# Adaptive-norm transformer block: spatial-gated MLP, index-selected attention, feed-forward

A Trainium2 kernel in Tile, and a series of changes to it. Each change is traced through the code, then its result is given.

The kernel runs one transformer block on 512 tokens: modulated norm, a gated spatial MLP branch, attention over keys chosen by an indexer, a gated merge, a feed-forward part and a final norm. Weights and modulation pieces form one list, `stream`; `ensure` loads its entries ahead as `room` allows and hands them in list order to `prep`, weights being split into high and low parts so that `mm3` can form three products per term. Modulation pieces are accumulated on V by `mac`, and `sec_tasks` turns each finished half section into gate or norm columns. SBUF and PSUM tiles share slots by tag, most tags with a single slot, and a tile's slot is free again after its last access. Semaphores come from Tile, while `tc.manual_schedule()` leaves each engine's queue in the order in which the code is written.

## The inputs

The reference program's inputs, by name, type and shape:

~~~text
x: float32 [1, 512, 1024]
c: float32 [1, 1024]
positions: int32 [1, 512]
w_ada: float32 [1, 1024, 6144]
b_ada: float32 [1, 6144]
norm1_g: float32 [1, 1024]
w_in: float32 [1, 1024, 6216]
gmlp_ln_g: float32 [1, 1024]
gmlp_ln_b: float32 [1, 1024]
gmlp_w_s: float32 [1, 8, 128, 128]
gmlp_b_s: float32 [1, 8, 128]
idx_k_ln_g: float32 [1, 64]
idx_k_ln_b: float32 [1, 64]
w_proj_a: float32 [1, 1024, 1024]
w_proj_b: float32 [1, 1024, 1024]
w_out: float32 [1, 1024, 1024]
norm2_g: float32 [1, 1024]
w_ffn_in: float32 [1, 1024, 5632]
w_ffn_out: float32 [1, 2816, 1024]
final_norm_g: float32 [1024]
~~~

## The kernel

This version passes the check below. Parts that the changes do not touch are left out, as marked.

~~~python
import math
from collections import deque
from contextlib import ExitStack
import concourse.bass as bass
import concourse.tile as tile
from concourse import mybir
from concourse._compat import with_exitstack
F32 = mybir.dt.float32
F32R = mybir.dt.float32r
I32 = mybir.dt.int32
AF = mybir.ActivationFunctionType
OP = mybir.AluOpType
AX = mybir.AxisListType
S = 512
D = 1024
DFF = 2816
EPS = 1e-6
MAGIC = 12582912.0
TWO_PI = (6.28125, 0.0019350051879882812, 3.019813448190689e-07, 1.0253131677018246e-11)
FILL = -3.0e38
TAKEN = -3.39e38
NEG = -1e30
@with_exitstack
def block_kernel(ctx: ExitStack, tc: tile.TileContext, x, positions, w_ada, b_ada, w_in,
# ... lines 25 to 27 left out
    T, V, A, P, SY = nc.tensor, nc.vector, nc.scalar, nc.gpsimd, nc.sync
    ctx.enter_context(tc.manual_schedule())
    base = ctx.enter_context(tc.tile_pool(name="base", bufs=1))
    psum = ctx.enter_context(tc.tile_pool(name="psum", bufs=1, space=bass.MemoryType.PSUM))
# ... lines 32 to 34 left out
    def bank(k, name="bank"):
        return psum.tile([128, 512], F32, name=name, tag=f"b{k}", bufs=1)
    def f(ap):
        return ap.bitcast(F32)
    def rows_bcast(vec, n):
        return bass.AP(tensor=vec.tensor, offset=vec.offset, ap=[[0, 128], [1, n]])
    def mm3(o, wl, rl, start, stop, **kw):
        (wh, wlo), (rh, rlo) = wl, rl
        T.matmul(o, wh, rh, start=start, stop=False, **kw)
        T.matmul(o, wh, rlo, start=False, stop=False, **kw)
        T.matmul(o, wlo, rh, start=False, stop=stop, **kw)
    stream, wseq, chunk = [], [], {}
    st = dict(dma=0, prep=0)
    RAWB = 3
    mrot = [0]
    def add_w(src, kts, c0, n, lo=None, where=None):
        stream.append(dict(kind="w", src=src, kts=kts, c0=c0, n=n, lo=lo or V, where=where))
        wseq.append(len(stream) - 1)
        return len(stream) - 1
    def add_m(dma, fn, early=False, mid=True):
        stream.append(dict(kind="m", fn=fn, dma=dma, early=early, mid=mid and not early))
        return len(stream) - 1
    def issue(i):
        e = stream[i]
        if e["kind"] == "m" and e["early"]:
            k = mrot[0]
            mrot[0] += 1
            raw = s2pair(k % 8, F32).rearrange("p a n -> p (a n)")
        elif e["kind"] == "m" and e["mid"]:
            raw = mid.tile([128, 1024], F32, name="mraw", tag="A2", bufs=1)
        else:
            raw = base.tile([128, 1024], F32, name="raw", tag="raw", bufs=RAWB)
        e["raw"] = raw
        if e["kind"] == "m":
            e["dma"](raw)
            return
        k0, nk, n = e["kts"][0], len(e["kts"]), e["n"]
        src = e["src"][k0 * 128:(k0 + nk) * 128, :]
        e["view"] = lambda t: t[:, :nk * n].rearrange("p (j n) -> p j n", j=nk)
        v = e["view"](raw)
        o = 0
        for c0, cn in (e["c0"] if isinstance(e["c0"], tuple) else ((e["c0"], n),)):
            SY.dma_start(v[:, :, o:o + cn], src[:, c0:c0 + cn].rearrange("(j p) n -> p j n", p=128))
            o += cn
    def prep(i):
# ... lines 80 to 84 left out
        if e["where"] is None:
            hi = base.tile([128, 1024], F32R, name="hi", tag="hi", bufs=3)
            lo = base.tile([128, 1024], F32R, name="lo", tag="lo", bufs=3)
        else:
            t = ffn[0].tile([128, 2, 1024], F32R, name="wx", tag=e["where"], bufs=1)
# ... lines 90 to 93 left out
    def ensure(upto):
        upto = min(upto, len(stream) - 1)
        while True:
            while st["dma"] < len(stream) and room(st["dma"]):
                issue(st["dma"])
                st["dma"] += 1
            if st["prep"] > upto:
                break
            prep(st["prep"])
            st["prep"] += 1
    def room(i):
        e = stream[i]
        pend = stream[st["prep"]:i]
        if e["kind"] == "m" and e["early"]:
            return sum(p["kind"] == "m" for p in pend) < 8
        if e["kind"] == "m" and e["mid"]:
            return all(p["kind"] == "w" for p in pend) and len(pend) <= 1
        return sum(p["kind"] == "w" or not (p["early"] or p["mid"]) for p in pend) < RAWB
    def get(i, ahead=2):
        k = wseq.index(i)
        ensure(wseq[min(k + ahead, len(wseq) - 1)])
        return chunk[i]
    cols = base.tile([128, 59], F32, name="cols")
# ... lines 117 to 123 left out
    cst = base.tile([128, 256], F32, name="cst")
    ident, triu = cst[:, 0:128], cst[:, 128:256]
    mid_stack = ExitStack()
    mid = mid_stack.enter_context(tc.tile_pool(name="mid", bufs=1))
    ffn = []
    def s2pair(k, dt=F32R, name="s2"):
        return base.tile([128, 2, S], dt, name=f"{name}{k}", tag=f"S2_{k}", bufs=1)
    wa = w_ada.rearrange("(p j) n -> p j n", j=8)
    accw = mid.tile([128, 4, 2, 2, 128], F32, name="accw", tag="P0", bufs=1)
    def mac(o, w, j, first):
        if first:
            V.tensor_scalar(o, w, cs[:, j:j + 1], None, op0=OP.mult)
        else:
            V.scalar_tensor_tensor(o, w, cs[:, j:j + 1], o, op0=OP.mult, op1=OP.add)
    def mod_w(kt):
        ids = []
        for half in range(2):
            def dma(raw, half=half):
                v = raw.rearrange("p (j s n) -> p j s n", j=4, s=2)
                for s in range(2):
                    SY.dma_start(v[:, :, s, :], wa[:, half * 4:half * 4 + 4,
                                 s * D + kt * 128:s * D + (kt + 1) * 128])
            def fn(raw, half=half):
                v = raw.rearrange("p (j s n) -> p j s n", j=4, s=2)
                for j in range(4):
                    mac(accw[:, kt % 4, j % 2], v[:, j], half * 4 + j, half == 0 and j < 2)
            ids.append(add_m(dma, fn, True))
        return ids
    acc = {}
    def mod_sec(sec):
        for half in range(2):
            for q in range(4):
                def dma(raw, half=half, q=q):
                    v = raw.rearrange("p (j n) -> p j n", j=2)
                    SY.dma_start(v, wa[:, 2 * q:2 * q + 2, sec * D + half * 512:sec * D + (half + 1) * 512])
                def fn(raw, half=half, q=q):
                    if q == 0:
                        acc[sec, half] = base.tile([128, 512], F32, name="acc", tag="acc", bufs=2)
                    v = raw.rearrange("p (j n) -> p j n", j=2)
                    for j in range(2):
                        mac(acc[sec, half], v[:, j], 2 * q + j, q == 0 and j == 0)
                    if q == 3:
                        sec_done.append((sec, half, tick[0] + 1))
                yield dma, fn
    def group(src, c0, n=256, K=8, mods=None, pool=False, where=None, nm=1, mraw=True):
        ids = []
        for k0 in range(0, K, 4):
            ids.append(add_w(src, list(range(k0, min(K, k0 + 4))), c0, n,
                             P if pool == 2 or pool and k0 % 8 == 0 else V, where.pop(0) if where else None))
            for _ in range(nm):
                m = next(mods, None) if mods is not None else None
                if m is not None:
                    add_m(*m, mid=mods is mm_ and mraw)
        return ids
    W1M, W1 = [], []
    for kt in range(8):
        W1M.append(mod_w(kt))
        W1.append(add_w(w_in, [kt], ((3072, 256), (3584, 512)), 768, P))
    W_Q = [group(w_in, 2048 + 256 * g) for g in range(2)]
    W_VKI = [add_w(w_in, kts, ((3328, 256), (4096, 72)), 328) for kts in ([0, 1, 2], [3, 4, 5], [6, 7])]
    W_Q += [group(w_in, 2048 + 256 * g, pool=g > 2) for g in range(2, 4)]
    def mods_mid():
        for sec in (2, 3, 4):
            yield from mod_sec(sec)
    mm_ = mods_mid()
    W_AV = [group(w_in, 1024 + 256 * g, pool=True) for g in range(4)]
    W_AU = [group(w_in, 256 * g, pool=2) for g in range(4)]
    W_GA, W_PA = [], []
    for g in range(4):
        W_GA.append(group(w_in, 4168 + 256 * g, mods=mm_, pool=2))
        W_PA.append(group(w_pa, 256 * g, mods=mm_, pool=2))
    W_GB = [group(w_in, 5192 + 256 * g, pool=2, mods=mm_, mraw=False) for g in range(4)]
    W_PB = [group(w_pb, 256 * g, pool=True) for g in range(4)]
    W_O = []
    for n_, (g, k0) in enumerate(((0, 0), (1, 0), (2, 0), (0, 4), (1, 4), (2, 4), (3, 0), (3, 4))):
        W_O.append((g, add_w(w_o, list(range(k0, k0 + 4)), 256 * g, 256, P if n_ == 2 else V,
                             f"E{n_ - 3}" if n_ >= 3 else None)))
    mg = mod_sec(5)
    W_F = []
    for g in range(11):
        wh = ["E5", "E6", "E0", "E1"] if g == 0 else None
        mods = mg if g else None
        W_F.append((group(w_ffn_in, 256 * g, mods=mods, where=wh, pool=2 * (g == 0)),
                    group(w_ffn_in, DFF + 256 * g, mods=mods, where=wh, pool=2 * (g == 0))))
    W_FO = [group(w_ffn_out, 256 * g, K=22) for g in range(4)]
    assert next(mm_, None) is None and next(mg, None) is None
    sec_done = []
    tick = [0]
    xt = []
    for i in range(4):
        t = base.tile([128, D], F32, name=f"x{i}", tag=f"X{i}", bufs=1)
        SY.dma_start(t, x[i * 128:(i + 1) * 128, :])
        xt.append(t)
        if i == 0:
            SY.dma_start(cst[:, 0:128], consts[:, 0:128])
        if i in (0, 2):
            issue(st["dma"])
            st["dma"] += 1
    posi = mid.tile([128, 128], I32, name="posi", tag="A0", bufs=1)
    P.dma_start(posi, positions)
    sm = base.tile([128, 64], F32, name="sm")
    mhalf = base.tile([128, 8], F32, name="mhalf")
    ones = base.tile([128, 128], F32, name="ones")
    P.memset(mhalf, -0.5)
    P.memset(ones, 1.0)
    def t512(name, dt=F32):
        return base.tile([128, 512], dt, name=name, tag="t512", bufs=3)
    def rstd(dst, src, n, scale):
        P.tensor_scalar(dst, src, scale, EPS, op0=OP.mult, op1=OP.add)
        P.tensor_tensor(dst, dst, mhalf[:, :n], op=OP.pow)
    def split(hi, lo, src):
        A.activation(hi, src, AF.Copy)
        V.tensor_sub(lo, src, f(hi))
    R = mid.tile([128, 6, 128], F32, name="ropes", tag="A1", bufs=1)
    posf, ang, nh, nl, t0 = R[:, 0], R[:, 1], R[:, 2], R[:, 3], R[:, 4]
    chain = []
    ch = chain.append
    ch(lambda: V.tensor_copy(posf, posi))
    ch(lambda: V.tensor_scalar(ang, posf, freq, None, op0=OP.mult))
    ch(lambda: V.tensor_scalar(nl, ang, float(1.0 / (2 * math.pi)), MAGIC, op0=OP.mult, op1=OP.add))
    ch(lambda: V.tensor_scalar(nl, nl, -MAGIC, None, op0=OP.add))
    ch(lambda: V.tensor_scalar(nh, nl, MAGIC * 2048.0, None, op0=OP.add))
    ch(lambda: V.tensor_scalar(nh, nh, -MAGIC * 2048.0, None, op0=OP.add))
    ch(lambda: V.tensor_sub(nl, nl, nh))
    for pi, which in ((0, nh), (0, nl), (1, nh), (1, nl), (2, nh), (2, nl), (3, nh)):
        ch(lambda pi=pi, which=which: V.scalar_tensor_tensor(ang, which, -TWO_PI[pi], ang, op0=OP.mult, op1=OP.add))
    for cmp, sgn in ((OP.is_gt, -1.0), (OP.is_lt, 1.0)):
        ch(lambda cmp=cmp, sgn=sgn: V.tensor_scalar(t0, ang, -sgn * math.pi, sgn * 2 * math.pi, op0=cmp, op1=OP.mult))
        ch(lambda: V.tensor_add(ang, ang, t0))
    ch(lambda: V.tensor_scalar(ang, ang, 3.1415925, -3.1415925, op0=OP.min, op1=OP.max))
    ch(lambda: V.scalar_tensor_tensor(nl, ang, -1.0, ang, op0=OP.mult, op1=OP.max))
    ch(lambda: V.tensor_scalar(nl, nl, -1.0, math.pi / 2, op0=OP.mult, op1=OP.add))
    sn = mid.tile([128, 4, 128], F32, name="sn", tag="A2", bufs=1)
    tab = {"i": mid.tile([128, 2, S], F32, name="tab_i", tag="G2", bufs=1),
           "q": mid.tile([128, 2, S], F32, name="tab_q", tag="G3", bufs=1)}
    P.memset(tab["i"][:, 0], 1.0)
    P.memset(tab["i"][:, 1], 0.0)
    def sines():
        A.activation(sn[:, 0:3:2], nl[:, None, :].to_broadcast([128, 2, 128]), AF.Sin)
        A.activation(sn[:, 1], ang, AF.Sin, scale=-1.0)
        A.activation(sn[:, 3], ang, AF.Sin)
    def table_dma(b):
        o = slice(b * 128, (b + 1) * 128)
        for h in range(2):
            SY.dma_start(tab["q"][h * 16:(h + 1) * 16, :, o], sn[b * 32:b * 32 + 16, 2 * h:2 * h + 2, :])
            for q in range(2):
                SY.dma_start(tab["i"][q * 64 + h * 8:q * 64 + h * 8 + 8, :, o],
                            sn[b * 32:b * 32 + 16:2, 2 * h:2 * h + 2, :])
    def run_chain(n):
        for _ in range(n):
            if chain:
                chain.pop(0)()
    junk = mid.tile([128, D], F32, name="junk", tag="P1", bufs=1)
# ... lines 277 to 288 left out
    Gc = base.tile([128, 2, 16], F32, name="Gc")
    gate_b = {1: base.tile([128, D], F32, name="gate1b")}
    P.dma_start(gate_b[1], rows_bcast(b_ada[0, 2 * D:3 * D], D))
    def sec_tasks(flush=False):
        tick[0] += 1
        while sec_done:
            sec, half, t = sec_done[0]
            if t == tick[0] and not flush:
                break
            sec_done.pop(0)
            a = acc[sec, half]
            p = bank(mbank[0], "mod")
            if sec in (2, 5):
                T.matmul(p, ones, a, start=True, stop=True)
                d = gate_b[1 if sec == 2 else 2][:, half * 512:(half + 1) * 512]
                V.tensor_add(d, d, p)
                continue
            for k in range(4):
                T.transpose(p[:, k * 128:(k + 1) * 128], a[:, k * 128:(k + 1) * 128], ident)
            o = slice(half * 4, half * 4 + 4)
            if sec == 3:
                d = Gc[:, 1, 8 + half * 4:12 + half * 4]
                V.tensor_reduce(d, p.rearrange("p (k n) -> p k n", k=4), op=OP.add, axis=AX.X)
                V.tensor_add(d, d, bsh2[:, o])
            else:
                d = Gc[:, 1, half * 4:half * 4 + 4]
                V.tensor_reduce(d, p.rearrange("p (k n) -> p k n", k=4), op=OP.add, axis=AX.X)
                V.tensor_add(d, d, bsc2[:, o])
                V.tensor_mul(d, d, n2c[:, o])
    mbank = [7]
    hT = [(base.tile([128, S], F32R, name=f"h{kt}", tag=f"S1_{kt}", bufs=1),
           base.tile([128, S], F32R, name=f"hl{kt}", tag=f"S1_{8 + kt}", bufs=1)) for kt in range(8)]
    hfs = {}
    def stage_T(kt):
        pm = bank(7, "modT")
        for s in range(2):
            for e in range(2):
                T.transpose(pm[:, (2 * s + e) * 128:(2 * s + e + 1) * 128], accw[:, kt % 4, e, s], ident)
        pt = bank(6, "xT")
        for i in range(4):
            T.transpose(pt[:, i * 128:(i + 1) * 128], xt[i][:, kt * 128:(kt + 1) * 128], ident)
        return pt, pm
    def stage_E(kt, pt, pm):
        mc = base.tile([128, 2], F32, name="mc", tag="mc", bufs=2)
        V.tensor_reduce(mc, pm.rearrange("p (s n) -> p s n", s=2), op=OP.add, axis=AX.X)
        g, sh = Gc[:, 0, kt:kt + 1], Gc[:, 0, 8 + kt:9 + kt]
        V.scalar_tensor_tensor(g, mc[:, 1:2], bsc1[:, kt:kt + 1], n1c[:, kt:kt + 1], op0=OP.add, op1=OP.mult)
        V.tensor_add(sh, mc[:, 0:1], bsh1[:, kt:kt + 1])
        A.activation(hT[kt][0], pt, AF.Identity, scale=g, bias=sh)
        hf = hfs[kt] = t512("hf")
        A.activation(hf, pt, AF.Identity, scale=g, bias=sh)
    for i in range(4):
        if i == 0:
            run_chain(14)
        if i % 2 == 0:
            ensure(W1M[0][i // 2])
        if i == 2:
            run_chain(3)
        if i == 3:
            V.scalar_tensor_tensor(junk[:, 512:], xt[i][:, 512:], 1.0, xt[i][:, 512:], op0=OP.mult, op1=OP.mult,
                                   accum_out=sm[:, 4:5])
            V.tensor_add(ss1[:, 3:4], ss1[:, 3:4], sm[:, 4:5])
            rstd(ss1[:, 3:4], ss1[:, 3:4], 1, 1.0 / D)
        V.tensor_scalar(xt[i], xt[i], ss1[:, i:i + 1], None, op0=OP.mult)
    ensure(W1[0])
    stage_E(0, *stage_T(0))
# ... lines 355 to 357 left out
    for kt in range(8):
        hi, lo = chunk[W1[kt]]
        if kt < 7:
            ensure(W1M[kt + 1][0])
        P.tensor_sub(hT[kt][1], hfs[kt], f(hT[kt][0]))
        if kt == 0:
            run_chain(100)
        elif kt == 1:
            sines()
# ... lines 367 to 374 left out
        hh, hl = hT[kt]
        kw = dict(skip_group_check=True)
        for m in range(6):
            T.matmul(outs[m], wl[m][0], hh, start=kt == 0, stop=False, **kw)
            T.matmul(outs[m], wl[m][1], hh, start=False, stop=False, **kw)
            if kt < 7 and m == 4:
                nx = stage_T(kt + 1)
        for m in range(6):
            T.matmul(outs[m], wl[m][0], hl, start=False, stop=kt == 7, **kw)
        if kt < 7:
            stage_E(kt + 1, *nx)
    SW16 = [(p + 16) % 32 for p in range(32)]
    SW8 = [(p + 8) % 16 if p < 16 else p for p in range(32)]
    rp = {}
    def rope_a(key, v, kind, m):
        sh = t512("sh")
        V.stream_shuffle(sh[:m], v, SW16 if kind == "q" else SW8)
        P.tensor_mul(sh[:m], sh[:m], tab[kind][:m, 1])
        V.tensor_mul(v, v, tab[kind][:m, 0])
        rp[key] = (v, sh[:m])
    def rope_b(key):
        v, sh = rp[key]
        V.tensor_add(v, v, sh)
    kf = mid.tile([128, 2, S], F32, name="kf", tag="A0", bufs=1)
    qif = [mid.tile([128, 2, S], F32, name=f"qif{i}", tag=f"G{i}", bufs=1) for i in range(2)]
    qi_h = [s2pair(k, F32R, "qih") for k in (0, 1)]
    qi_l = [s2pair(k, F32R, "qil") for k in (2, 3)]
    pv = []
    for m in range(4):
        A.activation(qif[m // 2][:, m % 2], pqi[m], AF.Copy)
    for e in range(2):
        A.activation(kf[:, e], pk[e], AF.Copy)
    def qi_a(m):
        rope_a(("qi", m), qif[m // 2][:, m % 2], "i", 128)
    def qi_b(m):
        rope_b(("qi", m))
        split(qi_h[m // 2][:, m % 2], qi_l[m // 2][:, m % 2], qif[m // 2][:, m % 2])
    k_hi = mid.tile([128, 2, S], F32R, name="k_hi", tag="k_hi", bufs=1)
    k_lo = mid.tile([128, 2, S], F32R, name="k_lo", tag="k_lo", bufs=1)
    def k_a(h):
        rope_a(("k", h), kf[:32, h], "q", 32)
    def k_b(h):
        rope_b(("k", h))
        split(k_hi[:, h], k_lo[:, h], kf[:, h])
    v_hi = mid.tile([128, 4, 256], F32R, name="v_hi", tag="v_hi", bufs=1)
    v_lo = mid.tile([128, 4, 256], F32R, name="v_lo", tag="v_lo", bufs=1)
    kit = mid.tile([128, 4, 64], F32, name="kit", tag="A1", bufs=1)
    kin = mid.tile([128, 4, 128], F32, name="kin", tag="A2", bufs=1)
    wi = mid.tile([128, 4, 8], F32, name="wi")
    bst = mid.tile([128, 4, 24], F32, name="bst")
    mv = mid.tile([128, 4, 2], F32, name="mv")
    rki = sm[:, 8:12]
    def ki_stats():
        for tk in range(4):
            A.activation(kit[:, tk], pv[tk][:, 256:320], AF.Copy)
        for tk in range(4):
            V.bn_stats(bst[:, tk, 0:6], kit[:, tk])
            V.bn_aggr(mv[:, tk], bst[:, tk, 0:6])
        rstd(rki, mv[:, :, 1], 4, 1.0)
        for tk in range(4):
            A.activation(wi[:, tk], pv[tk][:, 320:328], AF.Copy, scale=8 ** -0.5)
            A.activation(v_hi[:, tk], pv[tk][:, :256], AF.Copy)
    def ki_norm():
        for tk in range(4):
            V.tensor_scalar(kin[:, tk].rearrange("p (a n) -> p a n", a=2),
                            kit[:, tk, None, :].to_broadcast([128, 2, 64]), mv[:, tk, 0:1], rki[:, tk:tk + 1],
                            op0=OP.subtract, op1=OP.mult)
        for tk in range(4):
            V.tensor_sub(v_lo[:, tk], pv[tk][:, :256], f(v_hi[:, tk]))
    ki_t = mid.tile([128, 2, S], F32R, name="ki_t", tag="A3", bufs=1)
    ki_hi, ki_lo = ki_t[:, 0], ki_t[:, 1]
    kr = []
    kp = []
    def ki_T():
        kp.append(bank(4, "kiT"))
        for tk in range(4):
            T.transpose(kp[0][:, tk * 128:(tk + 1) * 128], kin[:, tk], ident)
    def ki_a():
        p = kp[0]
        kr.append(mid.tile([128, S], F32, name="kr", tag="A1", bufs=1))
        A.activation(kr[0], p, AF.Identity, scale=igc, bias=ibc)
        rope_a("ki", kr[0], "i", 128)
    def ki_b():
        rope_b("ki")
        split(ki_hi, ki_lo, kr[0])
    sco = [mid.tile([128, (i + 1) * 128], F32, name=f"sco{i}", tag=f"sco{i}", bufs=1) for i in range(4)]
    units = [(i, h) for i in (3, 2, 1) for h in range(8)]
    ibank = [0]
    ip = {}
    def idx_mm(u):
        i, h = u
        n = (i + 1) * 128
        p = bank(4 + ibank[0] % 4, "idx")
        ibank[0] += 1
        r = slice(64 * (h % 2), 64 * (h % 2) + 64)
        tt = slice(i * 128, (i + 1) * 128)
        m = h // 2
        mm3(p[:, :n], (qi_h[m // 2][r, m % 2, tt], qi_l[m // 2][r, m % 2, tt]), (ki_hi[r, :n], ki_lo[r, :n]), True, True)
        ip[u] = p
    def idx_acc(u):
        i, h = u
        n = (i + 1) * 128
        rl = t512("rl")
        A.activation(rl[:, :n], ip[u][:, :n], AF.Relu, scale=0.125)
        if h == 0:
            P.memset(sco[i], 0.0)
        V.scalar_tensor_tensor(sco[i], rl[:, :n], wi[:, i, h:h + 1], sco[i], op0=OP.mult, op1=OP.add)
        if h == 7:
            causal(i, FILL)
    def causal(i, fill):
        d = sco[i][:, i * 128:(i + 1) * 128]
        P.affine_select(d, d, pattern=[[-1, 128]], compare_op=OP.is_ge, fill=fill, base=0, channel_multiplier=1)
    m8s = {}
    def topk_max():
        for i in (3, 2, 1):
            m8s[i] = base.tile([128, 8], F32, name="m8", tag=f"m8_{i}", bufs=1)
            V.max(m8s[i], sco[i])
    def topk_replace():
        for i in (3, 2, 1):
            V.match_replace(out=sco[i], in_to_replace=m8s[i], in_values=sco[i], imm_value=TAKEN)
    def topk_end(i):
        V.tensor_scalar(sco[i], sco[i], -3.2e38, NEG, op0=OP.is_gt, op1=OP.mult)
    P.memset(sco[0], 0.0)
    causal(0, NEG)
    bg = deque()
    def run_bg(us):
        while bg and us > 0:
            cost, fn = bg.popleft()
            fn()
            us -= cost
    qf = [base.tile([128, 2, S], F32, name=f"qf{g}", tag=f"X{g}", bufs=1) for g in range(4)]
    def opt_b(ids, K, rhs, banks, evac, per_chunk=None, post=None):
        pb = [bank(b, "pb") for b in banks]
        for i in ids:
            if per_chunk:
                per_chunk()
            hi, lo = get(i)
            kts = stream[i]["kts"]
            for j, kt in enumerate(kts):
                for m in range(2):
                    cc = slice(m * 128, (m + 1) * 128)
                    mm3(pb[m], (hi[:, j, cc], lo[:, j, cc]), rhs[kt], kt == 0, kt == K - 1)
            if i == W_PB[3][-1]:
                ensure(W_O[2][1])
            if i == ids[-1]:
                evac(pb)
            if post:
                post()
            sec_tasks()
    def opt_a_mm(o, tk, hi, lo, kts, lhs, K, first=True):
        for j, kt in enumerate(kts):
            a = tuple(t[:, tk * 128:(tk + 1) * 128] for t in lhs[kt])
            mm3(o, a, (hi[:, j], lo[:, j]), kt == 0 and first, kt == K - 1, skip_group_check=True)
    def bank2(k, name):
        return bank(k, name).rearrange("p (a n) -> p a n", a=2)
    GB_ = [0]
    def nbanks():
        GB_[0] ^= 1
        return (0, 1) if GB_[0] else (2, 3)
    iu = [0, 0]
    def idx_accs():
        while iu[1] < iu[0]:
            idx_acc(units[iu[1]])
            iu[1] += 1
    def idx_mms(n):
        while iu[0] < 24 and n:
            idx_mm(units[iu[0]])
            iu[0] += 1
            n -= 1
    def q_rope(m):
        rope_a(("q", m), qf[m // 2][:32, m % 2], "q", 32)
    qstep = [0, 0]
    QT = {0: [lambda: qi_a(0), lambda: qi_a(1), lambda: qi_b(0)],
          1: [lambda: qi_a(2), lambda: qi_b(1)],
          2: [lambda: qi_a(3), lambda: qi_b(2), lambda: k_a(0)],
          3: [lambda: qi_b(3), lambda: k_a(1), lambda: k_b(0)],
          4: [lambda: k_b(1), lambda: q_rope(0)],
          5: [lambda: q_rope(1), lambda: rope_b(("q", 0))],
          6: [lambda: q_rope(2), lambda: rope_b(("q", 1))],
          7: [ki_stats, lambda: q_rope(3), lambda: rope_b(("q", 2)), ki_norm],
          8: [ki_a, lambda: rope_b(("q", 3)), ki_b],
          9: [],
          10: [lambda: q_rope(4)]}
    def q_tasks():
        s = qstep[0]
        qstep[0] += 1
        for fn in QT.get(s, []):
            fn()
        idx_accs()
    def q_post():
        s = qstep[0] - 1
        if s == 7:
            ki_T()
        if s >= 8:
            idx_mms(3)
    def vki():
        pv.extend(bank(b, f"pv{i}") for i, b in enumerate((4, 5, 2, 3)))
        for ci, i in enumerate(W_VKI):
            q_tasks()
            hi, lo = get(i)
            kts = stream[i]["kts"]
            for tk in range(4):
                for j, kt in enumerate(kts):
                    a = tuple(t[:, tk * 128:(tk + 1) * 128] for t in hT[kt])
                    mm3(pv[tk][:, :328], a, (hi[:, j], lo[:, j]), kt == 0, kt == 7)
    def q_evac(g):
        def ev(pb):
            for m in range(2):
                A.activation(qf[g][:, m], pb[m], AF.Copy)
        return ev
    for g in range(4):
# ... lines 586 to 588 left out
    vg = [mid.tile([128, 2, D], F32, name=f"vg{i}", tag=f"P{i}", bufs=1) for i in range(2)]
    lng = mid.tile([128, D], F32, name="lng", tag="G0", bufs=1)
    lnb = mid.tile([128, D], F32, name="lnb", tag="G1", bufs=1)
    ws = mid.tile([128, 8, 128], F32, name="ws", tag="A0", bufs=1)
# ... lines 593 to 596 left out
    def load_bs():
        late["bsb"] = mid.tile([128, 8, 128], F32, name="bsb", tag="G3", bufs=1)
        P.dma_start(late["bsb"], bass.AP(tensor=gmlp_b_s.tensor, offset=gmlp_b_s.offset,
                                         ap=[[0, 128], [128, 8], [1, 128]]))
    def ws_mask():
        late["wmT"] = mid.tile([128, 8, 128], F32, name="wmT", tag="G2", bufs=1)
        V.tensor_tensor(late["wmT"], ws, triu[:, None, :].to_broadcast([128, 8, 128]), op=OP.mult)
    VT = {0: [lambda: q_rope(5), lambda: rope_b(("q", 4))],
# ... lines 605 to 612 left out
    mva = mid.tile([128, 4, 2], F32, name="mva")
# ... lines 614 to 634 left out
    def ln_v(tk):
        V.bn_stats(bst[:, tk, 18:24], vg[tk // 2][:, tk % 2, 768:1024])
        V.bn_aggr(mva[:, tk], bst[:, tk])
    def ln_v2(tk):
        v = vg[tk // 2][:, tk % 2]
        V.scalar_tensor_tensor(v, v, mva[:, tk, 0:1], lng, op0=OP.subtract, op1=OP.mult)
        V.scalar_tensor_tensor(v, v, rva[:, tk:tk + 1], lnb, op0=OP.mult, op1=OP.add)
# ... lines 642 to 645 left out
    def mix_mm(m):
        p = mp[m] = bank(4 + mixb[0] % 3, "mix")
        mixb[0] += 1
        for n in range(4):
            T.matmul(p[:, n * 128:(n + 1) * 128], vg[n // 2][:, n % 2, m * 128:(m + 1) * 128], late["wmT"][:, m],
                     start=True, stop=True)
    def mix_ev(m):
        u, p = ub[m], mp[m]
        y = t512("y")
        V.tensor_tensor(y.rearrange("p (a n) -> p a n", a=4), p.rearrange("p (a n) -> p a n", a=4),
                        late["bsb"][:, m, None, :].to_broadcast([128, 4, 128]), op=OP.add)
        V.tensor_mul(y, y, u)
        split(yT[m][0], yT[m][1], y)
    ub = {}
    austep = [0, 0]
    AT = {2: [0], 3: [1], 4: [2, 3], 5: [4], 6: [5], 7: [6], 8: [7]}
    def au_post():
        for m in AT.get(austep[1], []):
            mix_mm(m)
        austep[1] += 1
    def au_tasks():
        s = austep[0]
        austep[0] += 1
        if s == 0:
            for tk in range(4):
                ln_v(tk)
            rstd(rva, mva[:, :, 1], 4, 1.0)
            run_bg(0.8)
        elif s == 1:
            ln_v2(0)
# ... lines 676 to 680 left out
            mix_ev(m)
        if s > 2:
            run_bg(1.6 if s < 8 else 2.0)
    def au_evac(g):
        def ev(pb):
            u = mid.tile([128, 2, S], F32, name="u", tag="A1" if g % 2 else "A0", bufs=1)
            for m in range(2):
                A.activation(u[:, m], pb[m], AF.Gelu_apprx_tanh)
                ub[2 * g + m] = u[:, m]
        return ev
    for g in range(4):
        opt_b(W_AU[g], 8, hT, nbanks(), au_evac(g), au_tasks, au_post)
    part = [mid.tile([128, 4, S], F32, name=f"part{i}", tag=f"P{i}", bufs=1) for i in range(2)]
    sig = {}
    def ga_evac(g):
        def ev(pb):
            sg = sig[g] = mid.tile([128, 2, S], F32, name="sg", tag="A3", bufs=1)
            for m in range(2):
                A.activation(sg[:, m], pb[m], AF.Sigmoid)
        return ev
    def pa_evac(g):
        def ev(pb):
            for m in range(2):
                k = 2 * g + m
                V.tensor_mul(part[k // 4][:, k % 4], pb[m], sig[g][:, m])
        return ev
    for g in range(4):
        opt_b(W_GA[g], 8, hT, nbanks(), ga_evac(g), au_tasks, au_post)
        opt_b(W_PA[g], 8, yT, nbanks(), pa_evac(g), au_tasks, au_post)
    gbt = [mid.tile([128, 2, S], F32, name=f"gb{g}", tag=f"G{g}", bufs=1) for g in range(4)]
    S2B = [s2pair(k, F32R, "yb") for k in range(8)]
    yb = [(S2B[m // 2][:, m % 2], S2B[4 + m // 2][:, m % 2]) for m in range(8)]
    aun = [(i, hp) for i in (3, 2, 1, 0) for hp in range(4)]
    AS = {}
    SCALE = 128 ** -0.5
    def at_split(u):
        i, hp = aun[u]
        qh = mid.tile([128, 2, 128], F32R, name="qh", tag="qh", bufs=2)
        ql = mid.tile([128, 2, 128], F32R, name="ql", tag="ql", bufs=2)
        split(qh, ql, qf[hp][:, :, i * 128:(i + 1) * 128])
        AS["q", u] = (qh, ql)
    def at_qk(u):
        i, hp = aun[u]
        nn = max((i + 1) * 128, 256)
        qh, ql = AS["q", u]
        g = hp // 2
        for e in range(2):
            p = bank(2 + e, "qk")
            mm3(p[:, :nn], (qh[:, e], ql[:, e]), (k_hi[:, g, :nn], k_lo[:, g, :nn]), True, True)
            AS["s", u, e] = p
    def at_soft_a(u):
        i, hp = aun[u]
        n = (i + 1) * 128
        if u % 3 == 2:
            pt = [t512("pt"), t512("pt")]
        else:
            t = mid.tile([128, 2, S], F32, name="pt", tag=f"A{u % 3}", bufs=1)
            pt = [t[:, 0], t[:, 1]]
        mx = base.tile([128, 8], F32, name="mx", tag="mx", bufs=3)
        for e in range(2):
            V.tensor_tensor_reduce(out=pt[e][:, :n], in0=AS["s", u, e][:, :n], in1=sco[i], scale=1.0,
                                   scalar=-3.4e38, op0=OP.add, op1=OP.max, accum_out=mx[:, e:e + 1])
        V.tensor_scalar(mx[:, 2:4], mx[:, 0:2], -SCALE, None, op0=OP.mult)
        AS["p", u] = (pt, mx)
    def at_exp(u):
        i, hp = aun[u]
        n = (i + 1) * 128
        pt, mx = AS["p", u]
        for e in range(2):
            A.activation(pt[e][:, :n], pt[e][:, :n], AF.Exp, scale=SCALE, bias=mx[:, 2 + e:3 + e],
                         accum_out=mx[:, 4 + e:5 + e])
    def at_soft_b(u):
        i, hp = aun[u]
        n = (i + 1) * 128
        pt, mx = AS["p", u]
        V.reciprocal(mx[:, 6:8], mx[:, 4:6])
        for e in range(2):
            V.tensor_scalar(pt[e][:, :n], pt[e][:, :n], mx[:, 6 + e:7 + e], None, op0=OP.mult)
    def at_T(u):
        i, hp = aun[u]
        pt, _ = AS["p", u]
        th = mid.tile([128, 4, 2, 128], F32R, name="th", tag="A2", bufs=1)
        tl = mid.tile([128, 4, 2, 128], F32R, name="tl", tag="A3", bufs=1)
        AS["t", u] = (th, tl)
        ev = []
        for s0 in range(0, i + 1, 2):
            ns = min(2, i + 1 - s0)
            p = bank(4 + s0 // 2, "pT")
            for s in range(ns):
                for e in range(2):
                    T.transpose(p[:, (s * 2 + e) * 128:(s * 2 + e + 1) * 128],
                                pt[e][:, (s0 + s) * 128:(s0 + s + 1) * 128], ident)
            o = th[:, s0:s0 + ns].rearrange("p s e n -> p (s e n)")
            ol = tl[:, s0:s0 + ns].rearrange("p s e n -> p (s e n)")
            ev.append((o, ol, p[:, :ns * 256]))
        return ev
    def at_pv(u):
        i, hp = aun[u]
        th, tl = AS["t", u]
        g = hp // 2
        p = bank(6, "pv")
        for s in range(i + 1):
            mm3(p[:, :256], (v_hi[:, s, g * 128:(g + 1) * 128], v_lo[:, s, g * 128:(g + 1) * 128]),
                (th[:, s].rearrange("p e n -> p (e n)"), tl[:, s].rearrange("p e n -> p (e n)")),
                s == 0, s == i)
        o = slice(i * 128, (i + 1) * 128)
        pp = p[:, :256].rearrange("p (e n) -> p e n", e=2)
        return S2B[hp][:, :, o], S2B[4 + hp][:, :, o], pp
    NU = len(aun)
    gbp = {}
    def gb_half(k):
        g, r = divmod(k, 4)
        i = W_GB[g][r // 2]
        hi, lo = get(i)
        if r == 0:
            gbp[g] = [bank(b, "pgb") for b in ((0, 1), (7, 0), (1, 7), (0, 1))[g]]
        for j in (2 * (r % 2), 2 * (r % 2) + 1):
            kt = stream[i]["kts"][j]
            for m in range(2):
                cc = slice(m * 128, (m + 1) * 128)
                mm3(gbp[g][m], (hi[:, j, cc], lo[:, j, cc]), hT[kt], kt == 0, kt == 7)
        if r == 3:
            for m in range(2):
                A.activation(gbt[g][:, m], gbp[g][m], AF.Copy)
        sec_tasks()
    mbank[0] = 6
    at_split(0)
    at_split(1)
    run_bg(1000)
    GBS = [0, 1, 2, 3, 4, 5, 6, 7, 8, 9, 10, 11, 12, 14, 16, 17]
    for s in range(NU + 3):
        if s >= 3:
            yh, yl, pp = at_pv(s - 3)
            A.activation(yh, pp, AF.Copy)
            V.tensor_sub(yl, pp, f(yh))
        if s < NU:
            at_qk(s)
            at_soft_a(s)
        if 2 <= s <= NU + 1:
            for o, ol, p in at_T(s - 2):
                A.activation(o, p, AF.Copy)
                V.tensor_sub(ol, p, f(o))
        if 1 <= s <= NU:
            at_soft_b(s - 1)
        if s < NU:
            at_exp(s)
        if s + 2 < NU:
            at_split(s + 2)
        if s in GBS:
            gb_half(GBS.index(s))
    for g in range(4):
        A.activation(gbt[g], gbt[g], AF.Sigmoid)
    for i in range(4):
        xt[i] = base.tile([128, D], F32, name=f"xr{i}", tag=f"X{i}", bufs=1)
        P.dma_start(xt[i], x[i * 128:(i + 1) * 128, :])
    mT = []
    for m in range(8):
        mT.append((base.tile([128, S], F32R, name=f"mh{m}", tag=f"S1_{m}", bufs=1),
                   base.tile([128, S], F32R, name=f"ml{m}", tag=f"S1_{8 + m}", bufs=1)))
    def pb_evac(g):
        def ev(pb):
            ts = {}
            for m in range(2):
                k = 2 * g + m
                t = ts[m] = t512("mg")
                V.tensor_mul(t, pb[m], gbt[g][:, m])
                V.tensor_add(t, t, part[k // 4][:, k % 4])
                A.activation(mT[k][0], t, AF.Copy)
            for m in range(2):
                k = 2 * g + m
                V.tensor_sub(mT[k][1], ts[m], f(mT[k][0]))
# ... lines 852 to 856 left out
    ffn.append(ctx.enter_context(tc.tile_pool(name="ffn", bufs=1)))
    gate_b[2] = ffn[0].tile([128, D], F32, name="gate2b")
    P.dma_start(gate_b[2], rows_bcast(b_ada[0, 5 * D:6 * D], D))
    fng = ffn[0].tile([128, D], F32, name="fng")
    P.dma_start(fng, rows_bcast(final_norm_g, D))
    ss2 = base.tile([128, 4, 5], F32, name="ss2")
    V.memset(ss2, EPS)
    r2 = sm[:, 16:20]
    def resid(p, g, tk, gate):
        cs_ = slice(g * 256, (g + 1) * 256)
        t = ffn[0].tile([128, 256], F32, name="rt", tag="rt", bufs=2)
        V.tensor_mul(t, p, gate[:, cs_])
        V.tensor_add(xt[tk][:, cs_], xt[tk][:, cs_], t)
        A.activation(t, xt[tk][:, cs_], AF.Square, scale=1.0 / 32, accum_out=ss2[:, tk, g:g + 1])
    def row_rstd(tk):
        V.tensor_reduce(r2[:, tk:tk + 1], ss2[:, tk], op=OP.add, axis=AX.X)
        P.tensor_tensor(r2[:, tk:tk + 1], r2[:, tk:tk + 1], mhalf[:, :1], op=OP.pow)
# ... lines 874 to 876 left out
    def norm2_x(half):
        for tk in (2 * half, 2 * half + 1):
            xn[tk] = ffn[0].tile([128, D], F32, name="xn", tag=f"xn{tk % 2}", bufs=1)
            if tk % 2:
                A.activation(xn[tk], xt[tk], AF.Copy, scale=r2[:, tk:tk + 1])
            else:
                V.tensor_scalar(xn[tk], xt[tk], r2[:, tk:tk + 1], None, op0=OP.mult)
# ... lines 884 to 932 left out
    for m in range(22):
        if m < 8:
            gT.append((base.tile([128, S], F32R, name=f"gh{m}", tag=f"S1_{m}", bufs=1),
                       base.tile([128, S], F32R, name=f"gl{m}", tag=f"S1_{8 + m}", bufs=1)))
        else:
            gT.append(None)
    def gtile(m):
        if gT[m] is None:
            t = ffn[0].tile([128, 4, S], F32R, name="gt", tag=f"E{(m - 8) // 2}", bufs=1)
            gT[m], gT[m + 1] = (t[:, 0], t[:, 1]), (t[:, 2], t[:, 3])
        return gT[m]
    fs = {}
    def f_evac(pb):
        for m in range(2):
            fs[m] = t512("fs")
            A.activation(fs[m], pb[m], AF.Silu)
    def fu_evac(g):
        def ev(pb):
            for m in range(2):
                k = 2 * g + m
                hi, lo = gtile(k)
                V.tensor_mul(fs[m], fs[m], pb[m])
                split(hi, lo, fs[m])
        return ev
# ... lines 957 to 976 left out
    xo = [base.tile([128, D], F32, name=f"xo{tk}", tag=f"S2_{tk}", bufs=1) for tk in range(4)]
    def scale_g(g, tk):
        cs_ = slice(g * 256, (g + 1) * 256)
        V.tensor_mul(xo[tk][:, cs_], xt[tk][:, cs_], fng[:, cs_])
# ... lines 981 to 1007 left out
_INS = ["x", "positions", "w_ada", "b_ada", "w_in", "gmlp_ln_g", "gmlp_ln_b", "gmlp_w_s", "gmlp_b_s",
        "w_proj_a", "w_proj_b", "w_out", "w_ffn_in", "w_ffn_out", "final_norm_g", "small", "consts"]
_OUTS = [((1, 512, 1024), "float32")]
def _constants():
    import numpy as np
    return np.concatenate([np.eye(128), np.triu(np.ones((128, 128)))], axis=1).astype(np.float32)
def _freqs():
    import numpy as np
    k = np.zeros((4, 32), np.float32)
    k[:, :16] = (500000.0 ** (-np.arange(0, 32, 2) / 32)).astype(np.float32)
    return k.reshape(128, 1)
def kernel(**inputs):
# ... lines 1020 to 1035 left out
    for name in _INS:
        a = _np.ascontiguousarray(given[name])
        arrays[f"in_{name}_dram"] = a
        args.append(nc.dram_tensor(f"in_{name}_dram", a.shape, _mybir.dt.from_np(a.dtype), kind="ExternalInput").ap())
    for i, (shape, dtype) in enumerate(_OUTS):
        dt = _mybir.dt.from_np(_np.dtype(dtype))
        args.append(nc.dram_tensor(f"out_{i}_dram", shape, dt, kind="ExternalOutput").ap())
# ... lines 1043 to 1048 left out
~~~

## The check

Each version is built for the chip and then run in the instruction-level simulator with its race detector on. The run must end, and the outputs must be finite and agree with the reference within bounds. A version can fail by a data race (a PSUM bank conflict among them), a semaphore race, a deadlock, NaN or inf, wrong values, a read of memory that it has not written, or a refusal by the build. The simulator fills memory that was never written with NaN and refuses most reads of bytes that still belong to an earlier tile. Tile gives a tile its slot at its first write; tiles of one tag take their slots in the order in which the code first writes them, while other ready work may be reordered; a deadlock over slots is found when the kernel is built.

## Change 1, to the kernel above

~~~diff
--- before.py
+++ after.py
@@ -173,7 +173,7 @@
             for _ in range(nm):
                 m = next(mods, None) if mods is not None else None
                 if m is not None:
-                    add_m(*m, mid=mods is mm_ and mraw)
+                    add_m(*m, mid=mods is mm_)
         return ids
     W1M, W1 = [], []
     for kt in range(8):
@@ -192,8 +192,8 @@
     for g in range(4):
         W_GA.append(group(w_in, 4168 + 256 * g, mods=mm_, pool=2))
         W_PA.append(group(w_pa, 256 * g, mods=mm_, pool=2))
-    W_GB = [group(w_in, 5192 + 256 * g, pool=2, mods=mm_, mraw=False) for g in range(4)]
-    W_PB = [group(w_pb, 256 * g, pool=True) for g in range(4)]
+    W_GB = [group(w_in, 5192 + 256 * g, pool=2) for g in range(4)]
+    W_PB = [group(w_pb, 256 * g, mods=mm_ if g in (1, 2) else None, pool=True, nm=2) for g in range(4)]
     W_O = []
     for n_, (g, k0) in enumerate(((0, 0), (1, 0), (2, 0), (0, 4), (1, 4), (2, 4), (3, 0), (3, 4))):
         W_O.append((g, add_w(w_o, list(range(k0, k0 + 4)), 256 * g, 256, P if n_ == 2 else V,
~~~

The change moves the last eight mm_ pieces from W_GB to two of the W_PB groups, two per chunk, and loads every mm_ piece through the mid tile mraw on tag A2. Two things are to be checked: whether every mraw first written in the attention loop can be released before a later th needs A2, and whether section 4 reaches Gc before its columns are used.

In the stream, `W_PB[1][0]` is followed by two m pieces, and `room` admits a mid piece when at most one entry, a weight, is pending. `GBS[14]` is 16, so `gb_half(14)` runs at s = 16 and its `get(W_GB[3][1])` ensures `W_PB[0][1]`. Only `W_PB[1][0]` is then pending before the first of those pieces, so its mraw takes A2's one slot. Its `mac` readers are reached when `get(W_PB[0][1])` ensures `W_PB[1][1]`, after the attention loop.

At s = 17, `at_T(15)` needs A2 for th. `A.activation(o, p, AF.Copy)` waits for mraw's slot, and mraw waits for its macs on V. Those are queued behind `V.tensor_sub(ol, p, f(o))`, which reads th; the Trainium skill (PSUM — Partial Sum Buffer) calls VectorE's queue strict FIFO. The circle is closed over one slot.

Section 4's last piece follows `W_PB[2][1]` and is reached by `get(W_PB[2][0])`; the `sec_tasks` after `W_PB[2][1]` writes Gc, ahead of `norm2_x`. That order is sound, but the build stops at A2.

Verdict: it deadlocks.

Result: the version deadlocked.

~~~text
DeadlockException: Deadlock detected!
Tile th_3920 (needed by I-3925, InstActivation from kernel.py::821) is waiting for a slot of tag 'A2' of pool 'mid' (bufs=1); all of that tag's slots are held by mraw_3900.
If the tiles on a line above must be live at the same time, raise bufs= for their tag or give some of them another tag.
  line 1043, in kernel: with _tile.TileContext(nc) as tc:
~~~

## Change 2, to the kernel above

~~~diff
--- before.py
+++ after.py
@@ -173,7 +173,7 @@
             for _ in range(nm):
                 m = next(mods, None) if mods is not None else None
                 if m is not None:
-                    add_m(*m, mid=mods is mm_ and mraw)
+                    add_m(*m, mid=mods is mm_)
         return ids
     W1M, W1 = [], []
     for kt in range(8):
@@ -192,8 +192,8 @@
     for g in range(4):
         W_GA.append(group(w_in, 4168 + 256 * g, mods=mm_, pool=2))
         W_PA.append(group(w_pa, 256 * g, mods=mm_, pool=2))
-    W_GB = [group(w_in, 5192 + 256 * g, pool=2, mods=mm_, mraw=False) for g in range(4)]
-    W_PB = [group(w_pb, 256 * g, pool=True) for g in range(4)]
+    W_GB = [group(w_in, 5192 + 256 * g, pool=2) for g in range(4)]
+    W_PB = [group(w_pb, 256 * g, mods=mm_, pool=True, nm=2) for g in range(4)]
     W_O = []
     for n_, (g, k0) in enumerate(((0, 0), (1, 0), (2, 0), (0, 4), (1, 4), (2, 4), (3, 0), (3, 4))):
         W_O.append((g, add_w(w_o, list(range(k0, k0 + 4)), 256 * g, 256, P if n_ == 2 else V,
~~~

The change takes the remaining mm_ pieces out of W_GB, offers them two per chunk to every W_PB group, and loads all of them through mraw on tag A2. Two things are to be checked: whether the W_PB chunks use up mm_ exactly as the assert demands, and whether the mraw loads that gb_half prefetches take A2 without blocking the th tiles still to be written.

`mods_mid` yields three sections of eight pieces, 24 in all. `W_GA` and `W_PA` draw one per chunk over 16 chunks, which leaves eight. With `nm=2` the four chunks of `W_PB[0]` and `W_PB[1]` draw these eight; the later groups get None from `next` and add nothing. The assert holds.

Two m pieces now stand directly behind `W_PB[0][0]`. `gb_half(10)`, at s = 10, calls `get(W_GB[2][1])`, which preps through `W_GB[3][1]`. Only `W_PB[0][0]` is pending before the first m piece, so `room` admits it and its mraw takes A2's one slot. `gb_half(12)` preps `W_PB[0][0]` and stops. The `mac` calls that read mraw come in `gb_half(14)`, at s = 16, when `W_PB[0][1]` is ensured.

At s = 11, `at_T(9)` needs A2 for th. `A.activation(o, p, AF.Copy)` waits for mraw, and mraw waits for macs on V that are queued behind `V.tensor_sub(ol, p, f(o))` of s = 11. That subtraction reads th, so none of the three can move.

Verdict: it deadlocks.

Result: the version deadlocked.

~~~text
DeadlockException: Deadlock detected!
Tile th_3670 (needed by I-3677, InstActivation from kernel.py::821) is waiting for a slot of tag 'A2' of pool 'mid' (bufs=1); all of that tag's slots are held by mraw_3633.
If the tiles on a line above must be live at the same time, raise bufs= for their tag or give some of them another tag.
  line 1043, in kernel: with _tile.TileContext(nc) as tc:
~~~

## Change 3, to the kernel above

~~~diff
--- before.py
+++ after.py
@@ -707,6 +707,7 @@
     for g in range(4):
         opt_b(W_GA[g], 8, hT, nbanks(), ga_evac(g), au_tasks, au_post)
         opt_b(W_PA[g], 8, yT, nbanks(), pa_evac(g), au_tasks, au_post)
+    run_bg(1000)
     gbt = [mid.tile([128, 2, S], F32, name=f"gb{g}", tag=f"G{g}", bufs=1) for g in range(4)]
     S2B = [s2pair(k, F32R, "yb") for k in range(8)]
     yb = [(S2B[m // 2][:, m % 2], S2B[4 + m // 2][:, m % 2]) for m in range(8)]
@@ -731,14 +732,10 @@
     def at_soft_a(u):
         i, hp = aun[u]
         n = (i + 1) * 128
-        if u % 3 == 2:
-            pt = [t512("pt"), t512("pt")]
-        else:
-            t = mid.tile([128, 2, S], F32, name="pt", tag=f"A{u % 3}", bufs=1)
-            pt = [t[:, 0], t[:, 1]]
+        pt = mid.tile([128, 2, S], F32, name="pt", tag="A0" if u % 2 else "A1", bufs=1)
         mx = base.tile([128, 8], F32, name="mx", tag="mx", bufs=3)
         for e in range(2):
-            V.tensor_tensor_reduce(out=pt[e][:, :n], in0=AS["s", u, e][:, :n], in1=sco[i], scale=1.0,
+            V.tensor_tensor_reduce(out=pt[:, e, :n], in0=AS["s", u, e][:, :n], in1=sco[i], scale=1.0,
                                    scalar=-3.4e38, op0=OP.add, op1=OP.max, accum_out=mx[:, e:e + 1])
         V.tensor_scalar(mx[:, 2:4], mx[:, 0:2], -SCALE, None, op0=OP.mult)
         AS["p", u] = (pt, mx)
@@ -747,7 +744,7 @@
         n = (i + 1) * 128
         pt, mx = AS["p", u]
         for e in range(2):
-            A.activation(pt[e][:, :n], pt[e][:, :n], AF.Exp, scale=SCALE, bias=mx[:, 2 + e:3 + e],
+            A.activation(pt[:, e, :n], pt[:, e, :n], AF.Exp, scale=SCALE, bias=mx[:, 2 + e:3 + e],
                          accum_out=mx[:, 4 + e:5 + e])
     def at_soft_b(u):
         i, hp = aun[u]
@@ -755,7 +752,7 @@
         pt, mx = AS["p", u]
         V.reciprocal(mx[:, 6:8], mx[:, 4:6])
         for e in range(2):
-            V.tensor_scalar(pt[e][:, :n], pt[e][:, :n], mx[:, 6 + e:7 + e], None, op0=OP.mult)
+            V.tensor_scalar(pt[:, e, :n], pt[:, e, :n], mx[:, 6 + e:7 + e], None, op0=OP.mult)
     def at_T(u):
         i, hp = aun[u]
         pt, _ = AS["p", u]
@@ -769,7 +766,7 @@
             for s in range(ns):
                 for e in range(2):
                     T.transpose(p[:, (s * 2 + e) * 128:(s * 2 + e + 1) * 128],
-                                pt[e][:, (s0 + s) * 128:(s0 + s + 1) * 128], ident)
+                                pt[:, e, (s0 + s) * 128:(s0 + s + 1) * 128], ident)
             o = th[:, s0:s0 + ns].rearrange("p s e n -> p (s e n)")
             ol = tl[:, s0:s0 + ns].rearrange("p s e n -> p (s e n)")
             ev.append((o, ol, p[:, :ns * 256]))
@@ -803,26 +800,24 @@
             for m in range(2):
                 A.activation(gbt[g][:, m], gbp[g][m], AF.Copy)
         sec_tasks()
-    mbank[0] = 6
     at_split(0)
     at_split(1)
-    run_bg(1000)
     GBS = [0, 1, 2, 3, 4, 5, 6, 7, 8, 9, 10, 11, 12, 14, 16, 17]
     for s in range(NU + 3):
+        if 1 <= s <= NU:
+            at_soft_b(s - 1)
         if s >= 3:
             yh, yl, pp = at_pv(s - 3)
             A.activation(yh, pp, AF.Copy)
             V.tensor_sub(yl, pp, f(yh))
         if s < NU:
             at_qk(s)
-            at_soft_a(s)
         if 2 <= s <= NU + 1:
             for o, ol, p in at_T(s - 2):
                 A.activation(o, p, AF.Copy)
                 V.tensor_sub(ol, p, f(o))
-        if 1 <= s <= NU:
-            at_soft_b(s - 1)
         if s < NU:
+            at_soft_a(s)
             at_exp(s)
         if s + 2 < NU:
             at_split(s + 2)
~~~

The change alternates pt between tags A0 and A1, reorders the softmax stages in the attention loop, runs run_bg(1000) earlier, and deletes mbank[0] = 6. Two things are to be checked: whether at_T(u) has finished reading pt before at_soft_a(u + 2) takes its tag, and whether the bank that sec_tasks takes for mod is never one of gb_half's open accumulators.

`at_soft_a(s)` takes the tag that unit s - 2 held, A0 for odd units and A1 for even ones. Within step s the transposes of `at_T(s - 2)` are written just before it, and `at_soft_b(s - 2)` ran at the top of step s - 1. The old pt's last readers precede the new first write, so this place holds.

`mbank = [7]` is no longer set to 6 for the loop. `gb_half(4)`, at s = 4, opens pgb on banks 7 and 0 and evacuates them only at `r == 3`, in `gb_half(7)`. Its `get(W_GB[1][0])` ensures `W_GB[2][0]`, passing the piece behind `W_GB[1][1]`: section 4, half 0, `q == 3`. The `sec_tasks` ending `gb_half(4)` meets `t == tick[0]` and breaks; the one ending `gb_half(5)` calls `bank(7, "mod")`.

The mod transposes wait for pgb's slot on b7, the only one. pgb waits for its Copy, which needs the matmuls of `gb_half(6)` and `gb_half(7)`. These stand behind the transposes, and the Trainium skill (TensorE: Matmul & The Clock Gate) says matmuls start in program order. T cannot advance.

Verdict: it deadlocks.

Result: the version deadlocked.

~~~text
DeadlockException: Deadlock detected!
Tile mod_3343 (needed by I-3344, InstMatmult from kernel.py::307) is waiting for a slot of tag 'b7' of pool 'psum' (bufs=1); all of that tag's slots are held by pgb_3264.
Tile raw_3405 (needed by I-3406, InstDMACopy from kernel.py::77) is waiting for a slot of tag 'raw' (without tag= or offset=, a tile's tag is its name) of pool 'base' (bufs=3); all of that tag's slots are held by raw_3120, raw_3256, raw_3262.
If the tiles on a line above must be live at the same time, raise bufs= for their tag or give some of them another tag.
  line 1038, in kernel: with _tile.TileContext(nc) as tc:
~~~

## Change 4, to the kernel above

~~~diff
--- before.py
+++ after.py
@@ -204,7 +204,7 @@
         wh = ["E5", "E6", "E0", "E1"] if g == 0 else None
         mods = mg if g else None
         W_F.append((group(w_ffn_in, 256 * g, mods=mods, where=wh, pool=2 * (g == 0)),
-                    group(w_ffn_in, DFF + 256 * g, mods=mods, where=wh, pool=2 * (g == 0))))
+                    group(w_ffn_in, DFF + 256 * g, mods=mods, where=wh)))
     W_FO = [group(w_ffn_out, 256 * g, K=22) for g in range(4)]
     assert next(mm_, None) is None and next(mg, None) is None
     sec_done = []
@@ -217,15 +217,16 @@
         if i == 0:
             SY.dma_start(cst[:, 0:128], consts[:, 0:128])
         if i in (0, 2):
-            issue(st["dma"])
-            st["dma"] += 1
+            issue(W1M[0][i // 2])
     posi = mid.tile([128, 128], I32, name="posi", tag="A0", bufs=1)
     P.dma_start(posi, positions)
     sm = base.tile([128, 64], F32, name="sm")
     mhalf = base.tile([128, 8], F32, name="mhalf")
-    ones = base.tile([128, 128], F32, name="ones")
+    ones = mid.tile([128, 128], F32, name="ones", tag="A3", bufs=1)
+    onesr = base.tile([128, 128], F32R, name="onesr")
     P.memset(mhalf, -0.5)
     P.memset(ones, 1.0)
+    V.tensor_copy(onesr, ones)
     def t512(name, dt=F32):
         return base.tile([128, 512], dt, name=name, tag="t512", bufs=3)
     def rstd(dst, src, n, scale):
~~~

The change drops the pool argument from one W_F group, issues the first W1M pieces by index without advancing st["dma"], moves ones to tag A3 of mid, and adds a rounded copy, onesr. Two things are to be checked: whether the last read of ones comes before another tile needs A3, and whether ensure leaves each W1M piece with a raw tile that its fn can read.

`P.memset(ones, 1.0)` gives ones the single A3 slot. `onesr` copies it, but `sec_tasks` still issues `T.matmul(p, ones, a, start=True, stop=True)` for sections 2 and 5. Section 2's first half is four pieces behind the chunks of `W_GA[0]` and `W_PA[0]`, so the earliest such matmul is in `W_PA[0]`'s `opt_b`. The next A3 tile is ki_t, first written by `split(ki_hi, ki_lo, kr[0])` in `ki_b`, at QT step 8, long before.

That write waits for ones, and ones waits for the `sec_tasks` matmuls. On T these stand behind the `idx_mm` products that `q_post` starts at step 8, which read ki_hi; the Trainium skill (TensorE: Matmul & The Clock Gate) keeps matmuls in program order. `idx_mm` waits for ki_t, so the circle closes over one slot.

With `st["dma"]` still 0, `ensure` issues both `W1M[0]` pieces again, on S2_2 and S2_3. `e["raw"]` names those tiles, which fn reads; the copies on S2_0 and S2_1 have no reader and go free once loaded. That place is wasteful but sound.

Verdict: it deadlocks.

Result: the version deadlocked.

~~~text
DeadlockException: Deadlock detected!
Tile raw_1096 (needed by I-1097, InstDMACopy from kernel.py::77) is waiting for a slot of tag 'raw' (without tag= or offset=, a tile's tag is its name) of pool 'base' (bufs=3); all of that tag's slots are held by raw_1051, raw_937, raw_984.
Tile ki_t_693 (needed by I-1090, InstActivation from kernel.py::236) is waiting for a slot of tag 'A3' of pool 'mid' (bufs=1); all of that tag's slots are held by ones_90.
If the tiles on a line above must be live at the same time, raise bufs= for their tag or give some of them another tag.
  line 1044, in kernel: with _tile.TileContext(nc) as tc:
~~~

## Change 5, to the kernel above

~~~diff
--- before.py
+++ after.py
@@ -342,13 +342,6 @@
             run_chain(14)
         if i % 2 == 0:
             ensure(W1M[0][i // 2])
-        if i == 2:
-            run_chain(3)
-        if i == 3:
-            V.scalar_tensor_tensor(junk[:, 512:], xt[i][:, 512:], 1.0, xt[i][:, 512:], op0=OP.mult, op1=OP.mult,
-                                   accum_out=sm[:, 4:5])
-            V.tensor_add(ss1[:, 3:4], ss1[:, 3:4], sm[:, 4:5])
-            rstd(ss1[:, 3:4], ss1[:, 3:4], 1, 1.0 / D)
         V.tensor_scalar(xt[i], xt[i], ss1[:, i:i + 1], None, op0=OP.mult)
     ensure(W1[0])
     stage_E(0, *stage_T(0))
@@ -408,7 +401,12 @@
         rope_a(("qi", m), qif[m // 2][:, m % 2], "i", 128)
     def qi_b(m):
         rope_b(("qi", m))
-        split(qi_h[m // 2][:, m % 2], qi_l[m // 2][:, m % 2], qif[m // 2][:, m % 2])
+        v = qif[m // 2][:, m % 2]
+        e, o = qi_h[m // 2][:, m % 2], qi_l[m // 2][:, m % 2]
+        A.activation(e[0:64], v[0:64], AF.Copy)
+        A.activation(o[64:128], v[64:128], AF.Copy)
+        V.tensor_sub(e[64:128], v[0:64], f(e[0:64]))
+        V.tensor_sub(o[0:64], v[64:128], f(o[64:128]))
     k_hi = mid.tile([128, 2, S], F32R, name="k_hi", tag="k_hi", bufs=1)
     k_lo = mid.tile([128, 2, S], F32R, name="k_lo", tag="k_lo", bufs=1)
     def k_a(h):
@@ -469,7 +467,9 @@
         r = slice(64 * (h % 2), 64 * (h % 2) + 64)
         tt = slice(i * 128, (i + 1) * 128)
         m = h // 2
-        mm3(p[:, :n], (qi_h[m // 2][r, m % 2, tt], qi_l[m // 2][r, m % 2, tt]), (ki_hi[r, :n], ki_lo[r, :n]), True, True)
+        t = (qi_l if h % 2 else qi_h)[m // 2][:, m % 2, tt]
+        T.matmul(p[:, :n], t, ki_hi[:, :n], start=True, stop=False)
+        T.matmul(p[:, :n], t[r], ki_lo[r, :n], start=False, stop=True)
         ip[u] = p
     def idx_acc(u):
         i, h = u
~~~

The change removes run_chain(3) and the separate statistics step for xt[3], and packs each head's query high and low halves into one 128-row operand, so idx_mm issues two matmuls. Two things are to be checked: whether ss1[:, 3:4] holds the complete reciprocal root when xt[3] is scaled, and whether the packed rows meet the matching rows of ki_hi and ki_lo for both head parities.

The deleted lines added `sm[:, 4:5]`, the squares of xt[3]'s columns from 512 on, to `ss1[:, 3:4]`, and then called `rstd` on it. Column 3 thus enters the loop as a sum of squares over the first 512 columns, not yet scaled by 1/D or raised to -0.5. Now `V.tensor_scalar(xt[i], xt[i], ss1[:, i:i + 1], None, op0=OP.mult)` multiplies xt[3] by that partial sum. xt[3] is rows 384 to 511, and `stage_T` carries it into those columns of every hT tile, so these 128 tokens enter all projections wrongly scaled. Dropping `run_chain(3)` is harmless: chain holds 21 steps, 14 run at i = 0, and `run_chain(100)` takes the other seven before `sines()`.

For an even head, `e` holds high rows at 0 to 63 and low rows at 64 to 127; `o` holds an odd head the other way round. kin repeats its 64 features, so the 128-row product with ki_hi sums high and low terms, and `t[r]` picks the high rows against `ki_lo[r]`. All three products remain. The wrong values come from xt[3] alone.

Verdict: it gives wrong values.

Result: the version gave wrong values.

~~~text
output 0 (1, 512, 1024): relative error 4.766e-01 (under 2e-2 is asked for); farthest at (0, 465, 781): 11.56102180480957 for -13.677011489868164
~~~

## Change 6, to the kernel above

~~~diff
--- before.py
+++ after.py
@@ -544,17 +544,17 @@
     def q_rope(m):
         rope_a(("q", m), qf[m // 2][:32, m % 2], "q", 32)
     qstep = [0, 0]
-    QT = {0: [lambda: qi_a(0), lambda: qi_a(1), lambda: qi_b(0)],
-          1: [lambda: qi_a(2), lambda: qi_b(1)],
-          2: [lambda: qi_a(3), lambda: qi_b(2), lambda: k_a(0)],
-          3: [lambda: qi_b(3), lambda: k_a(1), lambda: k_b(0)],
-          4: [lambda: k_b(1), lambda: q_rope(0)],
-          5: [lambda: q_rope(1), lambda: rope_b(("q", 0))],
-          6: [lambda: q_rope(2), lambda: rope_b(("q", 1))],
-          7: [ki_stats, lambda: q_rope(3), lambda: rope_b(("q", 2)), ki_norm],
-          8: [ki_a, lambda: rope_b(("q", 3)), ki_b],
-          9: [],
-          10: [lambda: q_rope(4)]}
+    QT = {0: [lambda: qi_a(0)],
+          1: [lambda: qi_a(1), lambda: qi_b(0)],
+          2: [lambda: qi_a(2), lambda: qi_b(1)],
+          3: [lambda: qi_a(3), lambda: qi_b(2)],
+          4: [lambda: k_a(0), lambda: qi_b(3)],
+          5: [lambda: k_a(1), lambda: k_b(0)],
+          6: [lambda: q_rope(0), lambda: k_b(1)],
+          7: [ki_stats, lambda: q_rope(1), lambda: rope_b(("q", 0)), ki_norm],
+          8: [ki_a, lambda: q_rope(2), lambda: rope_b(("q", 1)), ki_b],
+          9: [lambda: q_rope(3), lambda: rope_b(("q", 2))],
+          10: [lambda: q_rope(4), lambda: rope_b(("q", 3))]}
     def q_tasks():
         s = qstep[0]
         qstep[0] += 1
@@ -681,6 +681,9 @@
             mix_ev(m)
         if s > 2:
             run_bg(1.6 if s < 8 else 2.0)
+        if s == 23:
+            at_split(0)
+            at_split(1)
     def au_evac(g):
         def ev(pb):
             u = mid.tile([128, 2, S], F32, name="u", tag="A1" if g % 2 else "A0", bufs=1)
@@ -690,6 +693,15 @@
         return ev
     for g in range(4):
         opt_b(W_AU[g], 8, hT, nbanks(), au_evac(g), au_tasks, au_post)
+    aun = [(i, hp) for i in (3, 2, 1, 0) for hp in range(4)]
+    AS = {}
+    SCALE = 128 ** -0.5
+    def at_split(u):
+        i, hp = aun[u]
+        qh = mid.tile([128, 2, 128], F32R, name="qh", tag="qh", bufs=2)
+        ql = mid.tile([128, 2, 128], F32R, name="ql", tag="ql", bufs=2)
+        split(qh, ql, qf[hp][:, :, i * 128:(i + 1) * 128])
+        AS["q", u] = (qh, ql)
     part = [mid.tile([128, 4, S], F32, name=f"part{i}", tag=f"P{i}", bufs=1) for i in range(2)]
     sig = {}
     def ga_evac(g):
~~~

The change spreads the rope tasks in QT over later steps, defines at_split earlier, and also calls it for units 0 and 1 at au_tasks step 23. Two things are to be checked: whether every sh tile's t512 slot is released by a rope_b that does not wait behind a later t512 tile, and whether the repeated at_split calls find qf finished and qh and ql slots available.

Each `rope_a` takes one of three t512 slots, and its `rope_b` reads that sh on V. In QT steps 1 to 7 each step opens one sh and closes the previous one, so two are live. Step 8 enters with q1's sh, then opens ki's in `ki_a` and q2's in `q_rope(2)`, which makes three. The next task, `rope_b(("q", 1))`, needs no new slot, and `ki_b` frees another before step 9 opens q3's. `idx_accs` follows a step's tasks, so rl finds two slots beside q3's or q4's sh. Every close precedes the open that needs its slot.

W_AU gives `au_tasks` steps 0 to 7, and W_GA with W_PA gives 8 to 23. Units 0 and 1 are (3, 0) and (3, 1) and read qf[0] and qf[1], whose last `rope_b`, q3's, is in QT step 10. Their qh and ql have no access after `V.tensor_sub(lo, src, f(hi))`, because `AS = {}` is set again. Both slots of each tag are therefore free when the same units are split again before the loop, from unchanged qf.

Verdict: it passes the check.

Result: the version passed the check.
